# A change to a kernel

A Trainium2 kernel in Tile. Each change is traced through the code before it is run; then its result is given, and at the end why.

## The inputs

From the reference program:

~~~python
D_MODEL = 2048
BATCH = 1
SEQ = 256
DEPTH = 1
CHUNK = 64
Q_BLOCK = 128
D_PLE = 256
EPS = 1e-6
POOL_WIDTH = D_MODEL // 2
POOL_WINDOWS = (2, 4, 8, 16)
POOL_GROUPS = len(POOL_WINDOWS)
POOL_GROUP_WIDTH = POOL_WIDTH // POOL_GROUPS
V_HEAD = 128
MLA_HEADS = (D_MODEL // 2) // V_HEAD
MLA_WIDTH = MLA_HEADS * V_HEAD
QK_NOPE = 128
QK_ROPE = 64
QK_HEAD = QK_NOPE + QK_ROPE
Q_LORA = 512
KV_LORA = 512
ROPE_THETA = 10000.0
MIX_WIDTH = POOL_WIDTH + MLA_WIDTH
IN_COLS = POOL_WIDTH + Q_LORA + KV_LORA + QK_ROPE
PEER_HEADS = 8
PEER_NKEYS = 128
PEER_EXPERTS = PEER_NKEYS * PEER_NKEYS
PEER_DKEY = 256
PEER_HALF = PEER_DKEY // 2
PEER_TOPK = 16
PEER_TOK_BLOCK = 128
kernel_name = "hybrid_pool_mla_peer_ple"
_drawn_inputs = setup_inputs
def setup_inputs(seed: int = 0) -> dict:
    key = jax.random.key(seed)
    ks = jax.random.split(key, 24)
    f32 = jnp.float32
    def nrm(k, shape, scale):
        return jax.random.normal(k, shape, f32) * scale
    def gain(k, n):
        return 1.0 + 0.02 * jax.random.normal(k, (DEPTH, n), f32)
    x = jax.random.normal(ks[0], (BATCH, SEQ, D_MODEL), f32)
    p = jax.random.normal(ks[1], (DEPTH, BATCH, SEQ, D_PLE), f32)
    offs = jax.random.randint(ks[2], (BATCH, 1), 0, 4096, dtype=jnp.int32)
    positions = offs + jnp.arange(SEQ, dtype=jnp.int32)[None, :]
    return {
        "x": x,
        "p": p,
        "positions": positions,
        "mix_norm_gain": gain(ks[3], D_MODEL),
        "w_in": nrm(ks[4], (DEPTH, D_MODEL, IN_COLS), D_MODEL ** -0.5),
        "w_pool": nrm(ks[5], (DEPTH, POOL_GROUPS, POOL_GROUP_WIDTH, POOL_GROUP_WIDTH), POOL_GROUP_WIDTH ** -0.5),
        "pool_scale": 1.0 + 0.1 * jax.random.normal(ks[6], (DEPTH, POOL_WIDTH), f32),
        "q_lat_gain": gain(ks[7], Q_LORA),
        "kv_lat_gain": gain(ks[8], KV_LORA),
        "w_uq": nrm(ks[9], (DEPTH, Q_LORA, MLA_HEADS * QK_HEAD), Q_LORA ** -0.5),
        "w_ukv": nrm(ks[10], (DEPTH, KV_LORA, MLA_HEADS * (QK_NOPE + V_HEAD)), KV_LORA ** -0.5),
        "q_norm_gain": gain(ks[11], QK_HEAD),
        "k_norm_gain": gain(ks[12], QK_HEAD),
        "w_out": nrm(ks[13], (DEPTH, MIX_WIDTH, D_MODEL), MIX_WIDTH ** -0.5),
        "ffn_norm_gain": gain(ks[14], D_MODEL),
        "w_pq": nrm(ks[15], (DEPTH, D_MODEL, PEER_HEADS * PEER_DKEY), D_MODEL ** -0.5),
        "sub_k1": nrm(ks[16], (DEPTH, PEER_HEADS, PEER_NKEYS, PEER_HALF), PEER_HALF ** -0.5),
        "sub_k2": nrm(ks[17], (DEPTH, PEER_HEADS, PEER_NKEYS, PEER_HALF), PEER_HALF ** -0.5),
        "expert_u": nrm(ks[18], (DEPTH, PEER_EXPERTS, D_MODEL), D_MODEL ** -0.5),
        "expert_v": nrm(ks[19], (DEPTH, PEER_EXPERTS, D_MODEL), PEER_HEADS ** -0.5),
        "ple_norm_gain": gain(ks[20], D_MODEL),
        "w_ple_gate": nrm(ks[21], (DEPTH, D_MODEL, D_MODEL), D_MODEL ** -0.5),
        "w_ple_proj": nrm(ks[22], (DEPTH, D_PLE, D_MODEL), D_PLE ** -0.5),
    }
def setup_inputs(seed=0):
    import zlib
    import numpy as np
    out = dict(_drawn_inputs(seed))
    spreads = {}
    factors = {'mix_norm_gain': 3.13,
     'q_lat_gain': 8.0,
     'kv_lat_gain': 6.905,
     'q_norm_gain': 8.0,
     'k_norm_gain': 7.628,
     'ffn_norm_gain': 14.696,
     'ple_norm_gain': 64.0}
    for name, (base, spread) in spreads.items():
        noise = np.random.default_rng([zlib.crc32(name.encode()), seed]).standard_normal(out[name].shape)
        drawn = base * np.exp(spread * noise) if base else spread * noise
        out[name] = __import__('jax').numpy.asarray(drawn.astype(out[name].dtype))
    for name, factor in factors.items():
        out[name] = (out[name] * factor).astype(out[name].dtype)
    return out
~~~

## The kernel

This version passes the check below. Parts that the changes do not touch are left out, as marked.

~~~python
from collections import deque
import numpy as np
import concourse.bass as bass
import concourse.tile as tile
from concourse import mybir
F32 = mybir.dt.float32
F32R = mybir.dt.float32r
BF16 = mybir.dt.bfloat16
I32 = mybir.dt.int32
U32 = mybir.dt.uint32
AF = mybir.ActivationFunctionType
OP = mybir.AluOpType
AX = mybir.AxisListType
PSUM = bass.MemoryType.PSUM
DRAM = bass.MemoryType.DRAM
P = 128
T = 256
D = 2048
KT = D // P
EPS = 1e-6
NH = 8
NE = 128
# ... lines 23 to 29 stand in the diff
STAGES = (0, 96, 120, 128)
N0 = STAGES[1]
# ... lines 32 to 37 stand in the diff
ROPE_THETA = 10000.0
class Feed:
    def __init__(self, nc, pool, units, loads=2, splits=2, on_pool=()):
        self.nc, self.pool, self.units = nc, pool, units
        self.loads, self.splits, self.on_pool = loads, splits, on_pool
        self.raw = {}
        self.parts = [(u, i) for u, (_, cols, parts, _) in enumerate(units) for i in range(parts)]
        self.ready = deque()
        self.n_load = self.n_split = self.n_got = 0
        self.end = len(units)
    def load(self, upto):
        while self.n_load < min(upto + 1, self.end):
            src, cols, parts, by_part = self.units[self.n_load]
            if callable(src):
                self.raw[self.n_load] = src()
                self.n_load += 1
                continue
            raw = self.pool.tile([P, 2048], F32, name="raw", tag="raw")
            w = cols // parts
            if by_part:
                for i in range(parts):
                    self.nc.scalar.dma_start(raw[:, i * w:(i + 1) * w], src[:, i * w:(i + 1) * w])
            else:
                self.nc.sync.dma_start(raw[:, :cols], src)
            self.raw[self.n_load] = raw
            self.n_load += 1
    def split(self, upto):
        while self.n_split < min(upto + 1, len(self.parts)):
            u, i = self.parts[self.n_split]
            if u >= self.end:
                break
            self.load(u)
            _, cols, parts, _ = self.units[u]
            w = cols // parts
            r = self.raw[u][:, i * w:(i + 1) * w]
            hi = self.pool.tile([P, 1024], F32R, name="hi", tag="hi")
            lo = self.pool.tile([P, 1024], F32R, name="lo", tag="lo")
            self.nc.scalar.copy(hi[:, :w], r)
            eng = self.nc.gpsimd if self.n_split in self.on_pool else self.nc.vector
            eng.tensor_tensor(lo[:, :w], r, hi[:, :w].bitcast(F32), op=OP.subtract)
            self.ready.append((hi[:, :w], lo[:, :w], w))
            self.n_split += 1
    def get(self):
        u, _ = self.parts[self.n_got]
        self.load(u + self.loads)
        self.split(self.n_got + self.splits)
        self.n_got += 1
        return self.ready.popleft()
def emit(tc, a):
    nc = tc.nc
    pe, act, dve, pool, sp = nc.tensor, nc.scalar, nc.vector, nc.gpsimd, nc.sync
    def f32(x):
        return x.bitcast(F32)
    def open_pool(**kw):
        cm = tc.tile_pool(bufs=1, **kw)
        return cm, cm.__enter__()
    def close(*cms):
        for cm in cms:
            cm.__exit__(None, None, None)
    const_cm, const = open_pool(name="const")
    strm_cm = tc.tile_pool(name="stream", bufs=3)
    strm = strm_cm.__enter__()
    ps_cm = tc.tile_pool(name="ps", bufs=8, space=PSUM)
    psp = ps_cm.__enter__()
    dram_cm, dramp = open_pool(name="dram", space=DRAM)
    coefD = dramp.tile([ROWS + 1, T], F32, name="coefD")
    flag = const.tile([1, 1], I32, name="flag")
    s2_cm, s2 = open_pool(name="s2")
    def bank():
        return psp.tile([P, 512], F32, name="bank", tag="bank")
    units = []
    def unit(src, cols=2048, parts=2, by_part=False):
        units.append((src, cols, parts, by_part))
    for g in range(4):
        unit(a["w_in_q"][g], parts=4 if g == 0 else 2, by_part=g == 0)
    for c in range(2):
        for g in range(4):
            unit(a["w_in_kv"][c, g], 1152)
    for c in range(3):
        unit(a["w_uq"][c])
# ... lines 118 to 130 left out
    order = [(1, i) for i in range(EARLY)]
    for j in range(NE):
        unit(a["U"][j])
        if START <= j < START + BETWEEN:
# ... lines 135 to 139 left out
    todo = [[0, CAPS[0] - 1], [EARLY, CAPS[1]], [0, CAPS[2]]]
    total = [n - k for k, n in todo]
    while any(k < n for k, n in todo):
        c = max(range(3), key=lambda c: (todo[c][1] - todo[c][0]) / total[c])
        order.append((c, todo[c][0]))
        todo[c][0] += 1
    order.append((0, CAPS[0] - 1))
# ... lines 147 to 151 left out
    feed_v = Feed(nc, strm, [(lambda c=c, i=i: vst["load"](c, i), D, 2, False) for c, i in order[BETWEEN:]], loads=3,
                  on_pool=ON_POOL)
    side = deque()
    def hook(n=1):
        for _ in range(n):
            if side:
                side.popleft()()
    def flush():
        while side:
            side.popleft()()
# ... lines 162 to 168 left out
    def split(hi, lo, src):
        act.copy(hi, src)
        dve.tensor_tensor(lo, src, f32(hi), op=OP.subtract)
    def evac_scaled(dst, ps, scale):
        act.activation(dst, ps, AF.Copy, scale=scale)
    def tok_mm(kts, n, lhs, psl, after=None, t_major=False):
        lh, ll = lhs
        kts = list(kts)
        i = 0
        part = 0
        while i < len(kts):
# ... lines 180 to 192 left out
            (after or hook)(*((part,) if after else ()))
# ... lines 194 to 208 left out
    h = [fr.tile([P, D], F32, name=f"h{t}") for t in range(2)]
    f1_cm, f1 = open_pool(name="front1")
    gx = f1.tile([P, 64 + T], F32, name="gx", tag="qkr", bufs=2)
    sp.dma_start(gx, a["gains_x0"])
    warm = f1.tile([P, 512], F32, name="warm", tag="junk", bufs=2)[:, 0:8]
# ... lines 214 to 219 left out
    def load_x(g):
        xr = f1.tile([P, 4, T], F32, name="xr", tag="xr", bufs=2)
# ... lines 222 to 242 left out
    def rsqrt_mean(dst, ss, n, tmp_pool):
        w = dst.shape[-1]
        v = tmp_pool.tile([P, 8], F32, name="rs_v", tag="rs_v", bufs=4)
        dve.tensor_scalar(v[:, :w], ss, 1.0 / n, EPS, op0=OP.mult, op1=OP.add)
        pool.tensor_tensor(dst, v[:, :w], nhalf[:, :w], op=OP.pow)
    zp = [f1.tile([P, 1024], F32, name=f"zp{t}", tag="zp", bufs=2) for t in range(2)]
# ... lines 249 to 252 left out
    def junk(n, dt=F32):
        return f1.tile([P, 512], F32, name="junk", tag="junk", bufs=2)[:, :n]
# ... lines 255 to 266 left out
    tok_mm(range(KT), 512, (xH, xL), psl, after=after_q)
# ... lines 268 to 279 left out
    zrow = f1.tile([P, 512], F32, name="zrow", tag="junk", bufs=2)[0:1, :T]
# ... lines 281 to 289 left out
    zl = [f1.tile([P, 1024], F32, name=f"zl{t}", tag="xr", bufs=2) for t in range(2)]
# ... lines 291 to 293 left out
    def x_norm():
        for t in range(2):
            dve.tensor_reduce(ss1[:, t:t + 1], ssx[:, t, :], axis=AX.X, op=OP.add)
        rsqrt_mean(rstd1, ss1, D, f1)
# ... lines 298 to 317 left out
    def tables(t):
# ... lines 319 to 333 left out
        sincos.append(sc)
    side.append(lambda: lat_stats(0))
    for cb in range(4):
        side.append(lambda cb=cb: lat_T(cb))
    side.append(lambda: tables(0))
    side.append(lambda: tables(1))
    for t in range(2):
        for q in (0, 2):
            side.append(lambda t=t, q=q: (x_stats(t, q), x_stats(t, q + 1)))
    side.append(x_norm)
# ... lines 344 to 357 left out
    for cb in range(4, 8):
        side.append(lambda cb=cb: lat_T(cb))
    lat_norm(0)
    side.append(lambda: (lat_stats(1), kr_stats()))
    side.append(lambda: lat_norm(1))
# ... lines 363 to 370 left out
    qrT = f1.tile([P, 4, T], F32, name="qrT", tag="xr", bufs=2)
    krT = f1.tile([P, 4, T], F32, name="krT", tag="xr", bufs=2)
# ... lines 373 to 376 left out
    qkr = [f1.tile([P, 2, NH, 64], F32, name=f"qkr{t}", tag="qkr", bufs=2) for t in range(2)]
# ... lines 378 to 411 left out
    def k_rot(t):
        kr1 = f1.tile([P, 1, 64], F32, name="krope", tag="krope", bufs=2)
# ... lines 414 to 417 left out
    for t in range(2):
        side.extend([lambda t=t: q_stats(t, 0), lambda t=t: q_stats(t, 1), lambda t=t: q_norm(t),
# ... lines 420 to 440 left out
    for t in range(2):
        side.extend([lambda t=t: k_stats(t, 0), lambda t=t: k_stats(t, 1), lambda t=t: k_norm(t),
                     lambda t=t: k_rot(t)])
    for j in range(4):
        for which in range(2):
            side.append(lambda j=j, which=which: (head_T(j, True, which), head_T(j, False, which)))
# ... lines 447 to 460 left out
    def scores(j):
        sb = []
        for i in range(2):
# ... lines 464 to 474 left out
            sb.append((o0, o1))
        pp = f1.tile([P, 768], F32, name="pp", tag="qkr", bufs=2)
        for i in range(2):
            mx = f1.tile([P, 2], F32, name="mx", tag="mx", bufs=4)
            sm = f1.tile([P, 2], F32, name="sm", tag="sm", bufs=4)
            softmax(sb[i][0], pp[:, 384 * i:384 * i + P], mx[:, 0:1], sm[:, 0:1])
            softmax(sb[i][1], pp[:, 384 * i + P:384 * (i + 1)], mx[:, 1:2], sm[:, 1:2])
        probs[j] = pp
    pTs = {}
    def probs_T(j):
        pp = probs.pop(j)
        for i in range(2):
            pt = bank()
            for b in range(3):
                pe.transpose(pt[:, b * P:(b + 1) * P], pp[:, 384 * i + b * P:384 * i + (b + 1) * P], ident)
# ... lines 490 to 492 left out
    def heads_out(j):
# ... lines 494 to 501 left out
        split(yH[:, 8 + 2 * j:10 + 2 * j, :].rearrange("p a b -> p (a b)"),
# ... lines 503 to 506 left out
    for c in range(8):
# ... lines 508 to 511 left out
        split(dH[:, c, :], dL[:, c, :], pt[:, :T])
# ... lines 513 to 529 left out
    def w_out_half(half, n, after=None):
# ... lines 531 to 535 left out
    for j in range(4):
        def after_heads(part, j=j):
            if part == 1:
                probs_T(j)
            elif part == 3:
# ... lines 541 to 547 left out
    gt_cm, gt = open_pool(name="gt", side="right")
# ... lines 549 to 561 left out
    sel_cm, sel = open_pool(name="sel", side="right")
# ... lines 563 to 570 left out
    hd = dramp.tile([2, P, D], F32, name="hd")
# ... lines 572 to 589 left out
    for n in range(4):
        w_out_half(1, n)
        if n < 3:
            side.extend([lambda n=n: h_T(n, 0), lambda n=n: h_T(n, 1), lambda n=n: h_stats(n)])
    flush()
    def h_end(step):
# ... lines 596 to 598 left out
        else:
# ... lines 600 to 603 left out
            rsqrt_mean(rstd2, ss2, D, f2)
    ones = f2.tile([P, P], F32, name="ones")
    pool.memset(ones, 1.0)
    def make_R():
        pt = bank()
        for t in range(2):
            dg = f2.tile([P, P], F32, name="dg", tag="dg", bufs=2)
# ... lines 611 to 613 left out
    def make_xn(kt):
        dve.tensor_tensor(hg[:, kt, :], hg[:, kt, :], R, op=OP.mult)
        split(xnH[:, kt, :], xnL[:, kt, :], hg[:, kt, :])
# ... lines 617 to 624 left out
    def top16(vals, idx, src, n):
        rest = sel.tile([P, 256], F32, name="rest", tag="rest", bufs=2)
# ... lines 627 to 633 left out
    def select_pairs(t, hh):
        cand = sel.tile([P, TOPK, TOPK], F32, name="cand", tag="cand", bufs=2)
# ... lines 636 to 644 left out
    def lookup(t, half, h0):
        hs = slice(h0, h0 + 4)
        eq = sel.tile([P, 4 * TOPK, TOPK], F32, name="eq", tag="eq", bufs=1)
# ... lines 648 to 654 left out
    def gates(t):
        g = sel.tile([P, NH, TOPK], F32, name="g", tag="g", bufs=2)
        sm = sel.tile([P, NH], F32, name="gsm", tag="gsm", bufs=2)
# ... lines 658 to 682 left out
    def key_scores(j):
# ... lines 684 to 689 left out
        if j % 4 == 3:
# ... lines 691 to 694 left out
            for hh in (h0, h0 + 1):
                for t in range(2):
                    side.extend([lambda t=t, hh=hh: select_keys(t, hh, 0), lambda t=t, hh=hh: select_keys(t, hh, 1),
                                 lambda t=t, hh=hh: select_pairs(t, hh)])
    for j in range(16):
        ps = bank()
        def after_pq(part, j=j):
            if j == 0:
                h_end(0)
            else:
                key_scores(j - 1)
                hook()
        feat_mm(hgH, hgL, ps, after_pq)
        qp = f2.tile([P, T], F32, name="qp", tag="qp", bufs=2)
# ... lines 709 to 712 left out
        elif j == 1:
# ... lines 714 to 716 left out
            if j >= 14:
                make_xn(j)
    st = {"tiles": 0, "groups": 0, "wk": None, "CB": None, "n_used": 0, "n_list": 0, "oh": deque(),
          "pace": 0.0, "vp": None, "asked": 0, "due": deque()}
    cms = {}
    onehots = {}
    def open_wk():
        close(sel_cm)
        cms["wk"], st["wk"] = open_pool(name="wk", side="right")
        cms["B"], pB = open_pool(name="actB", side="right")
        st["CB"] = pB.tile([P, 64, T], F32, name="CB")
    def pairs(x):
        return x.rearrange("p t (i c) -> p t i c", c=2)
    def group_hots(g):
        wk = st["wk"]
        onehots[g] = []
        sh = [P, 2, 64, 2]
        for u in range(2):
            tk = 4 * g + 2 * u
            oo = wk.tile([P, 4, 2, P], BF16, name="oo", tag="oo", bufs=3)
            m1 = wk.tile([P, 2, P], BF16, name="m1", tag="m1")
            cols = iotab.rearrange("p (i c) -> p i c", c=2)[:, None].to_broadcast(sh)
            dve.tensor_tensor(pairs(m1), cols, e1T[:, tk:tk + 2, None, :].to_broadcast(sh), op=OP.is_equal)
            dve.tensor_tensor(pairs(oo[:, 3]), cols, e2T[:, tk:tk + 2, None, :].to_broadcast(sh), op=OP.is_equal)
            for k in range(2):
                (pool if k else dve).tensor_tensor(pairs(oo[:, k]), pairs(m1),
                                                   gT[:, k, tk:tk + 2, None, :].to_broadcast(sh), op=OP.mult)
            for i in range(2):
                evac_scaled(oo[:, 2, i], m1[:, i], gT2[:, tk + i:tk + i + 1])
                onehots[g].append((oo[:, 3, i], [oo[:, k, i] for k in range(3)]))
    def group(g):
        pt = bank()
        for i, (o2, o1) in enumerate(onehots.pop(g)):
            for k in range(3):
                pe.matmul(pt[:, i * P:(i + 1) * P], o2, o1[k], start=(k == 0), stop=(k == 2))
        pv = pt.rearrange("p (t i) -> p i t", t=4)
        ts = slice(4 * g, 4 * g + 4)
        for C, base in ((CA, 0), (st["CB"], 64)):
            m = min(max(st["tiles"] - base, 0), 64)
            if m > 0:
                dve.tensor_tensor(C[:, 0:m, ts], pv[:, base:base + m, :], C[:, 0:m, ts], op=OP.mult)
            if m < 64:
                act.copy(C[:, m:64, ts], pv[:, base + m:base + 64, :])
        st["groups"] += 1
    def u_done(j, ps):
        C = CA if j < 64 else st["CB"]
        dst = C[:, j % 64, :]
        c = 4 * st["groups"]
        if c < T:
            act.activation(dst[:, c:], ps[:, c:T], AF.Gelu_apprx_tanh)
        if c > 0:
            tmp = st["wk"].tile([P, T], F32, name="gl", tag="gl")
            act.activation(tmp[:, :c], ps[:, :c], AF.Gelu_apprx_tanh)
            dve.tensor_tensor(dst[:, :c], tmp[:, :c], dst[:, :c], op=OP.mult)
        st["tiles"] += 1
    coef_rows = (coefD[1:1 + P * N0, :].rearrange("(p i) t -> p i t", i=N0),
                 coefD[1 + P * N0:, :].rearrange("(p i) t -> p i t", i=NE - N0))
    spans = deque([(8 * i, 8 * i + 8) for i in range(15)] + [(120, 124), (124, 126), (126, 127), (127, 128)])
    def write_coefs(eng):
        lo, hi = spans.popleft()
        C, b = (CA, 0) if lo < 64 else (st["CB"], 64)
        rows, r = (coef_rows[0], 0) if lo < N0 else (coef_rows[1], N0)
        eng.dma_start(rows[:, lo - r:hi - r, :], C[:, lo - b:hi - b, :])
    def kept(n, name):
        return st["wk"].tile([P, n], F32, name=name, tag="oo", bufs=3)
    def ring(shape, dt, name):
        return st["vp"].tile(shape, dt, name=name, tag="lt", bufs=3)
    def used(lo, hi, b):
        if "used" not in st:
            ut = kept(512, "used")
            st["used"] = ut[:, 0:2 * P].rearrange("p (b i) -> p b i", b=2)
            st["k1"] = ut[:, 2 * P:3 * P].bitcast(BF16).rearrange("p (k c) -> p k c", c=2)
            pool.iota(st["k1"], pattern=[[1, P], [0, 2]], base=1, channel_multiplier=0,
                      allow_small_or_imprecise_dtypes=True)
        C, o = (CA, 0) if lo < 64 else (st["CB"], 64)
        tc.keep_in_program_order(dve.tensor_reduce(
            st["used"][:, b, lo:hi], C[:, lo - o:hi - o, b * P:(b + 1) * P], axis=AX.X, op=OP.max,
            apply_absolute_value=True))
        st["n_used"] = hi
    def open_vp():
# ... lines 797 to 803 stand in the diff
        st["cb"] = ct[:, 0:3 * P].rearrange("p (c i) -> p c i", c=3)
        st["tot"] = ct[:, 3 * P:6 * P].rearrange("p (c i) -> p c i", c=3)
        st["ones"], st["tri"] = ct[:, 6 * P:7 * P], ct[:, 7 * P:8 * P]
        pool.memset(st["cb"], 0.0)
        pool.memset(st["ones"], 1.0)
        pool.memset(st["tri"], 1.0)
        pool.affine_select(out=st["tri"], in_=st["tri"], compare_op=OP.is_gt, fill=0.0, base=0,
                           pattern=[[1, P]], channel_multiplier=-1)
        lt = kept(512, "lf")
        st["lf"] = lt[:, 0:2 * NL].rearrange("p (a n) -> p a n", a=2)
        st["lohi"] = lt[:, 2 * NL:2 * NL + 2 * P].bitcast(BF16).rearrange("p (a i c) -> p a i c", a=2, c=2)
    def classes(s):
        lo, hi = STAGES[s:s + 2]
        w = hi - lo
        m = st["used"][:, :, lo:hi]
        cf = ring([P, 2, P], F32, "cf")
        st["cf"] = [cf[:, 0, :w], m[:, 0], m[:, 1]]
        st["pos"] = cf[:, 1, :w]
        dve.tensor_scalar(m, m, 0.0, None, op0=OP.is_gt)
        dve.tensor_tensor(cf[:, 0, :w], m[:, 0], m[:, 1], op=OP.mult)
        dve.tensor_tensor(m, m, cf[:, 0:1, :w].to_broadcast([P, 2, w]), op=OP.subtract)
        dve.tensor_copy(st["cb"][:, 0, lo:hi], cf[:, 0, :w])
        dve.tensor_copy(st["cb"][:, 1:3, lo:hi], m)
    def totals(s):
        tt = bank()
        for c in range(3):
            pe.matmul(tt[:, c * P:(c + 1) * P], st["cb"][:, c], st["ones"], start=True, stop=True)
        act.copy(st["tot"].rearrange("p a b -> p (a b)"), tt[:, :3 * P])
    def ranks(s):
        lo, hi = STAGES[s:s + 2]
        st["rank"] = bank()
        for c in range(3):
            r = st["rank"][:, c * P:c * P + hi - lo]
            pe.matmul(r, st["tri"], st["cb"][:, c, lo:hi], start=True, stop=False)
            pe.matmul(r, st["tot"][:, c], st["tri"][:, lo:hi], start=False, stop=True)
    def places(s):
        lo, hi = STAGES[s:s + 2]
        w = hi - lo
        pos = st["pos"]
        okt = ring([P, 2, P], F32, "ok")
        ok, tmp = okt[:, 0, :w], okt[:, 1, :w]
        for c in range(3):
# ... lines 846 to 852 stand in the diff
            if c:
                dve.tensor_tensor(pos, pos, tmp, op=OP.add)
        dve.tensor_scalar(pos, pos, -1.0, None, op0=OP.add)
    def places2(s):
        lo, hi = STAGES[s:s + 2]
        w = hi - lo
        lt = ring([P, 2, P], I32, "lhi")
        lhi = lt[:, :, :w]
        dve.tensor_copy(lhi[:, 1], st["pos"])
        dve.tensor_single_scalar(lhi[:, 0], lhi[:, 1], P - 1, op=OP.bitwise_and)
        dve.tensor_single_scalar(lhi[:, 1], lhi[:, 1], 7, op=OP.arith_shift_right)
        dve.tensor_copy(st["lohi"][:, :, :w], lhi[:, :, :, None].to_broadcast([P, 2, w, 2]))
        st["list"] = bank()
    def places3(s):
        cf = st["cf"]
        dve.tensor_tensor(cf[1], cf[1], cf[2], op=OP.add)
# ... lines 869 to 876 stand in the diff
            sh = [P, 4, n // 2, 2]
# ... lines 878 to 884 stand in the diff
        dve.tensor_tensor(pairs(oh[:, 0]), pairs(oh[:, 0]),
# ... lines 886 to 894 stand in the diff
            st["n_list"] += 1
    def list_end(s):
        into_list(s)
        out = st["list"][:, :2 * NL].rearrange("p (a n) -> p a n", a=2)
        if s == 0:
            dve.tensor_copy(st["lf"], out)
        else:
            dve.tensor_tensor(st["lf"], out, st["lf"], op=OP.add)
    def indices(i):
        v1, i2 = st["lf"][:, 0, :NT], st["lf"][:, 1, :NT]
        rows = ring([P, 2, NT], F32, "rows")
        rv, rc = rows[:, 0], rows[:, 1]
        late = ring([P, NT], F32, "late")
        dve.scalar_tensor_tensor(rv, v1, float(P), i2, op0=OP.mult, op1=OP.add)
        dve.tensor_scalar(rv, rv, -float(P), 0.0, op0=OP.add, op1=OP.max)
        dve.tensor_scalar(late, i2, float(NE - 2 * N0), float((P - 1) * N0), op0=OP.mult, op1=OP.add)
        dve.scalar_tensor_tensor(late, v1, N0 + 0.5, late, op0=OP.is_gt, op1=OP.mult)
        dve.scalar_tensor_tensor(rc, i2, float(N0), v1, op0=OP.mult, op1=OP.add)
        dve.tensor_tensor(rc, rc, late, op=OP.add)
        for c in (1, 2):
            seg = rc[:, TILE0[c]:TILE0[c] + CAPS[c]]
            dve.tensor_scalar(seg, seg, 2.0, c - 1.0, op0=OP.mult, op1=OP.add)
        dve.tensor_copy(vst["idx"][i], rows)
    def set_flag():
        dve.tensor_reduce(over[:, 3:4], over[:, 0:3], axis=AX.X, op=OP.max)
        pt = bank()
        pe.matmul(pt[0:1, 0:1], over[:, 3:4], over[:, 3:4], start=True, stop=True)
# ... lines 922 to 931 stand in the diff
        return vst["idx"][0 if c == 1 and i < EARLY else 1][:, which, n:n + 1]
    def load_v(c, i):
        if vst["n"] < BETWEEN + 3 or vst["n"] % 2:
            raw = st["vp"].tile([P, D], F32, name="vraw", tag="vraw", bufs=3)
        else:
            raw = strm.tile([P, D], F32, name="raw", tag="raw")
        vst["n"] += 1
        pool.indirect_dma_start(out=raw, out_offset=None, in_=a["V"],
                                in_offset=bass.IndirectOffsetOnAxis(ap=row(c, i, 0), axis=0))
        return raw
    vst["load"] = load_v
    half_rows = coefD.rearrange("r (b t) -> (r b) t", b=2)
    def coef_load(c, i):
        w = T if c == 0 else P
        cr = st["vp"].tile([P, T], F32, name="cr", tag="cr", bufs=4)
        src = coefD if c == 0 else half_rows
        if c == 1 and i < EARLY:
            src = src[0:2 * (1 + P * N0), :]
        pool.indirect_dma_start(out=cr[:, :w], out_offset=None, in_=src,
                                in_offset=bass.IndirectOffsetOnAxis(ap=row(c, i, 1), axis=0))
        return cr[:, :w]
    def coef_split(cr):
        w = cr.shape[-1]
        ch = st["vp"].tile([P, T], F32R, name="ccH", tag="ccH", bufs=3)
        cl = st["vp"].tile([P, T], F32R, name="ccL", tag="ccL", bufs=3)
        split(ch[:, :w], cl[:, :w], cr)
        return ch, cl
    crs, ccs, acc = deque(), deque(), [None, None]
    turns = [[j for j, (c, _) in enumerate(order) if c in (0, t + 1)] for t in range(2)]
    def first_coefs():
        while spans[0][0] < STAGES[1]:
            write_coefs(sp)
        crs.extend(coef_load(*order[n]) for n in range(3))
    def last_tile(after):
        ch, cl = ccs.popleft()
        parts = [feed_v.get() for _ in range(2)]
        for t in range(2):
            ts = slice(t * P, (t + 1) * P)
            for n in range(4):
                vh, vl, _ = parts[n // 2]
                ns = slice(512 * (n % 2), 512 * (n % 2 + 1))
                mm3(acc[t][n], ch[:, ts], cl[:, ts], vh[:, ns], vl[:, ns], start=False, stop=True)
            after(t)
    def v_tile(n, f, after=lambda i: None):
        c = order[n][0]
        if n + 3 < NT:
            crs.append(coef_load(*order[n + 3]))
        if n == 0:
            ccs.append(coef_split(crs.popleft()))
        if crs:
            ccs.append(coef_split(crs.popleft()))
        ch, cl = ccs.popleft()
        for i in range(2):
            vh, vl, _ = f.get()
            for t in ((0, 1) if c == 0 else (c - 1,)):
                if acc[t] is None:
                    acc[t] = [bank() for _ in range(4)]
                ts = slice(t * P, (t + 1) * P) if c == 0 else slice(0, P)
                for q in range(2):
                    ns = slice(512 * q, 512 * (q + 1))
                    mm3(acc[t][2 * i + q], ch[:, ts], cl[:, ts], vh[:, ns], vl[:, ns],
                        start=(n == turns[t][0]), stop=(n == turns[t][-1]))
# ... lines 994 to 1000 stand in the diff
    for j in range(NE):
        ps = bank()
        if j == 0:
            def after_u0(part):
                key_scores(15)
            feat_mm(xnH, xnL, ps, after_u0)
            close(f2_cm, f_cm)
            cms["A"], pA = open_pool(name="actA")
            CA = pA.tile([P, 64, T], F32, name="CA")
            for t in range(2):
                side.append(lambda t=t: decode(t))
                for half in range(2):
                    for h0 in (0, 4):
                        side.append(lambda t=t, half=half, h0=h0: lookup(t, half, h0))
                side.append(lambda t=t: gates(t))
                side.append(lambda t=t: slots_T(t))
            side.append(open_wk)
            side.append(lambda: group_hots(0))
            for g in range(64):
                side.append(lambda g=g: group(g))
                if g + 1 < 64:
                    side.append(lambda g=g: group_hots(g + 1))
        else:
            feat_mm(xnH, xnL, ps, u_hook)
        u_done(j, ps)
        if st["groups"] == 64:
            while st["asked"] < 120 and st["asked"] + 8 <= j + 1:
                for b in range(2):
                    side.append(lambda lo=st["asked"], b=b: used(lo, lo + 8, b))
                st["asked"] += 8
                if st["asked"] in STAGES:
                    st["due"].append(STAGES.index(st["asked"]) - 1)
            if j % 2 == 0 and spans[0][1] + 2 <= st["tiles"]:
                write_coefs(sp)
            if st["vp"] is None and spans[0][0] >= 64 and st["n_used"] >= 64:
                open_vp()
            if st["vp"] is not None and st["due"]:
                s = st["due"].popleft()
                side.extend(stage_tasks(s))
                if s == 0:
                    side.extend([lambda: indices(0), first_coefs])
        if j == NE - 2:
            side.extendleft(lambda b=b: used(120, 127, b) for b in range(2))
        u_hook()
        if START <= j < START + BETWEEN:
            v_tile(j - START, feed, lambda i: u_hook() if i else None)
    flush()
    feed.load(held - 1)
# ... lines 1049 to 1055 stand in the diff
    def proj(n, between=lambda: None):
        psl = [bank(), bank()]
        wh, wl, _ = feed.get()
        for kt in range(2):
            for t in range(2):
                ts, ns = slice(t * P, (t + 1) * P), slice(512 * kt, 512 * (kt + 1))
                mm3(psl[t], pH[:, kt, ts], pL[:, kt, ts], wh[:, ns], wl[:, ns], start=kt == 0, stop=kt == 1)
            if kt == 0:
                between()
        for t in range(2):
            yield lambda t=t: act.copy(pp[t][:, 512 * n:512 * (n + 1)], psl[t])
# ... lines 1067 to 1092 stand in the diff
        h2 = [pl.tile([P, D], F32, name=f"h2{t}") for t in range(2)]
        for t in range(2):
# ... lines 1095 to 1111 stand in the diff
            feed.load(held + 1)
    def tail(acc, pl, h2, last, filler):
        sse = pl.tile([P, 2, 4], F32, name="sse")
        ss3 = pl.tile([P, 2], F32, name="ss3")
        rstd3 = pl.tile([P, 2], F32, name="rstd3")
        gH = s2.tile([P, KT, T], F32R, name="gH", tag="yH")
        gL = s2.tile([P, KT, T], F32R, name="gL", tag="yL")
        def add_values(n, ts=range(2)):
            for t in ts:
                hs = h2[t][:, 512 * n:512 * (n + 1)]
                dve.tensor_tensor(hs, acc[t][n], hs, op=OP.add)
        def h2_stats(n):
            for t in range(2):
                jk = pl.tile([P, 512], F32, name="junk3", tag="junk3", bufs=2)
                act.activation(jk, h2[t][:, 512 * n:512 * (n + 1)], AF.Square, accum_out=sse[:, t, n:n + 1])
        def h2_T(n):
            pts = [bank(), bank()]
            for half, pt in enumerate(pts):
                for i in range(2):
                    kt = 4 * n + 2 * half + i
                    for t in range(2):
                        pe.transpose(pt[:, i * T + t * P:i * T + (t + 1) * P], h2[t][:, kt * P:(kt + 1) * P], ident)
            for i in range(2):
                for half, pt in enumerate(pts):
                    kt = 4 * n + 2 * half + i
                    split_scaled(gH[:, kt, :], gL[:, kt, :], pt[:, i * T:(i + 1) * T], g_ple[:, kt:kt + 1])
        def rstd():
            for t in range(2):
                dve.tensor_reduce(ss3[:, t:t + 1], sse[:, t, :], axis=AX.X, op=OP.add)
            rsqrt_mean(rstd3, ss3, D, pl)
        steps = [lambda: h2_T(1), lambda: (add_values(2), h2_stats(0)), lambda: h2_T(2),
                 lambda: (add_values(3), h2_stats(1)), lambda: h2_T(3), lambda: (h2_stats(2), h2_stats(3)),
                 rstd, lambda: None]
        in_order = tc.manual_schedule(engines={mybir.EngineType.PE, mybir.EngineType.DVE, mybir.EngineType.Activation})
        in_order.__enter__()
        last(add_values)
        h2_T(0)
        filler()
        for n in range(4):
            psl = [bank(), bank()]
            tok_mm(range(KT), 512, (gH, gL), psl, t_major=n == 3,
                   after=(lambda part: steps[part]()) if n == 0 else None)
            if n == 0:
                in_order.__exit__(None, None, None)
            for t in range(2):
                for q in range(2 if n == 3 else 1):
                    w = 256 if n == 3 else 512
                    o = pl.tile([P, 512], F32, name="o", tag="o", bufs=4)[:, :w]
                    cs = slice(512 * n + w * q, 512 * n + w * (q + 1))
                    act.activation(o, psl[t][:, w * q:w * (q + 1)], AF.Sigmoid, scale=rstd3[:, t:t + 1])
                    dve.tensor_tensor(o, o, pp[t][:, cs], op=OP.mult)
                    dve.tensor_tensor(o, o, h2[t][:, cs], op=OP.add)
                    (sp if n == 3 and t == 1 and q == 1 else act).dma_start(a["out"][t * P:(t + 1) * P, cs], o)
    def last_adds(add_values):
        def after(t):
            if t == 0:
                feed.split(feed.n_got)
            for n in range(2):
                add_values(n, [t])
            if t == 1:
                feed.split(feed.n_got + 1)
        last_tile(after)
    tail(acc, pl, h2, last_adds, lambda: proj_all(3))
    close(e_cm)
    def all_values():
        fb_cm, fb = open_pool(name="fb", side="right")
        zero = fb.tile([P, 512], F32R, name="zero")
        wide = fb.tile([P, 512], F32, name="wide")
        pool.memset(wide, 0.0)
        act.copy(zero, wide)
        acc = [[bank() for _ in range(4)] for _ in range(2)]
        for t in range(2):
            for n in range(4):
                pe.matmul(acc[t][n], zero[:, :P], zero, start=True, stop=False)
        Vt = a["V"].rearrange("(i p) d -> i p d", p=P)
        for rows, i0 in ((coef_rows[0], 0), (coef_rows[1], N0)):
            with tc.For_i(0, rows.shape[1], 1) as j:
                raw = fb.tile([P, D], F32, name="fraw")
                sp.dma_start(raw, Vt[bass.ds(j + i0, 1)].rearrange("i p d -> p (i d)"))
                cr = fb.tile([P, T], F32, name="fcr")
                sp.dma_start(cr, rows[:, bass.ds(j, 1), :].rearrange("p i t -> p (i t)"))
                vh = fb.tile([P, D], F32R, name="fvh")
                vl = fb.tile([P, D], F32R, name="fvl")
                split(vh, vl, raw)
                ch = fb.tile([P, T], F32R, name="fch")
                cl = fb.tile([P, T], F32R, name="fcl")
                split(ch, cl, cr)
# ... lines 1199 to 1208 left out
    with tc.If(n_over > 0):
# ... lines 1210 to 1212 left out
        for n in range(4):
            for g in range(4):
                again.append((a["w_gate"][n, g], 2048, 2, False))
# ... lines 1216 to 1221 left out
    close(cms["V"], cms["wk"], gt_cm, s2_cm, dram_cm, ps_cm, strm_cm, const_cm)
# ... lines 1223 to 1229 left out
    return np.ascontiguousarray(m.reshape(4, 2, P, T).transpose(2, 1, 0, 3), dtype=np.float32)
# ... lines 1231 to 1269 left out
def kernel(**inputs):
# ... lines 1271 to 1277 left out
    aps["out"] = nc.dram_tensor("out_h", (T, D), F32, kind="ExternalOutput").ap()
    with tile.TileContext(nc, schedule_with_timeline_sim=True) as tc:
        with tc.manual_schedule(engines={mybir.EngineType.SP}):
            emit(tc, aps)
    r = _run(nc, [{f"in_{k}": v for k, v in arrays.items()}], core_ids=[0])
    return r.results[0]["out_h"].reshape(1, T, D)
~~~

## The check

Each version is built for the chip and then run in the instruction-level simulator with its race detector on. The run must end, and the outputs must be finite and agree with the reference within bounds. A version can fail by a data race, a semaphore race, a deadlock, NaN or inf, wrong values, a read of memory that it has not written, or a refusal by the build. The simulator fills memory that was never written with NaN and refuses most reads of bytes that still belong to an earlier tile. Tile gives a tile its slot at its first write; tiles of one tag take their slots in the order in which the code first writes them, while other ready work may be reordered; a deadlock over slots is found when the kernel is built.

## Change 1, to the kernel above

~~~diff
--- before.py
+++ after.py
@@ -23,7 +23,7 @@
 TOPK = 16
 NEG = -3.0e38
 MASK = -1.0e30
-CAPS = (33, 32, 32)
+CAPS = (32, 32, 32)
 TILE0 = (0, CAPS[0], CAPS[0] + CAPS[1])
 NT = sum(CAPS)
 ROWS = NE * P
@@ -32,6 +32,7 @@
 EARLY = 17
 BETWEEN = 11
 START = 116
+H2 = 21
 ON_POOL = (1, 2)
 NL = NT + NT % 2
 WINDOWS = (2, 4, 8, 16)
@@ -797,7 +798,8 @@
         close(cms["A"])
         cms["V"], vp = open_pool(name="vp")
         st["vp"] = vp
-        st["pr"] = vp.tile([P, 2 * T], F32, name="pr")
+        st["pp"] = [vp.tile([P, D], F32, name=f"pp{t}") for t in range(2)]
+        st["pr"] = st["pp"][1][:, :2 * T]
         sp.dma_start(st["pr"], a["pT"])
         vst["idx"] = [vp.tile([P, 2, NT], I32, name=f"idx{i}") for i in range(2)]
         ct = kept(512, "ct").bitcast(BF16)
@@ -846,7 +848,7 @@
             r = st["rank"][:, c * P:c * P + w]
             cf = st["cf"][c]
             dve.scalar_tensor_tensor(ok, r, CAPS[c] * P - 0.5, cf, op0=OP.is_lt, op1=OP.mult)
-            if c == 1 and s == len(STAGES) - 2:
+            if c == 1 and s > 0:
                 dve.scalar_tensor_tensor(ok, r, EARLY * P - 0.5, ok, op0=OP.is_gt, op1=OP.mult)
             dve.tensor_tensor(cf, cf, ok, op=OP.subtract)
             dve.scalar_tensor_tensor(tmp if c else pos, r, TILE0[c] * P + 1.0, ok, op0=OP.add, op1=OP.mult)
@@ -869,8 +871,7 @@
         dve.tensor_tensor(cf[1], cf[1], cf[0], op=OP.add)
         dve.tensor_reduce(over[:, s:s + 1], cf[1], axis=AX.X, op=OP.max)
     def columns(s, k):
-        if s < 2:
-            into_list(s)
+        into_list(s, 1)
         j = k - STAGES[s]
         lohi = st["lohi"]
         def among(a, n):
@@ -878,7 +879,7 @@
             return (iotab[:, :n].rearrange("p (i c) -> p i c", c=2)[:, None].to_broadcast(sh),
                     a[:, :, None, :].to_broadcast(sh))
         ol = ring([P, 4, P], BF16, "ol")
-        oh = st["vp"].tile([P, 2, 4, NL], BF16, name="oh", tag="oh", bufs=2)
+        oh = st["vp"].tile([P, 2, 4, NL], BF16, name="oh", tag="oh", bufs=3)
         dve.tensor_tensor(pairs(ol), *among(lohi[:, 0, j:j + 4], P), op=OP.is_equal)
         dve.tensor_tensor(pairs(oh[:, 0]), *among(lohi[:, 1, j:j + 4], NL), op=OP.is_equal)
         dve.tensor_scalar(oh[:, 1], oh[:, 0], i2col, None, op0=OP.mult)
@@ -886,9 +887,9 @@
                           st["k1"][:, k:k + 4, None, :].to_broadcast([P, 4, NL // 2, 2]), op=OP.mult)
         for i in range(4):
             st["oh"].append((ol[:, i], oh[:, :, i]))
-    def into_list(s):
+    def into_list(s, keep=0):
         out = st["list"][:, :2 * NL].rearrange("p (a n) -> p a n", a=2)
-        while st["oh"]:
+        while len(st["oh"]) > 4 * keep:
             ol, oh = st["oh"].popleft()
             k = st["n_list"]
             pe.matmul(out, ol, oh, start=(k == STAGES[s]), stop=(k == STAGES[s + 1] - 1))
@@ -922,10 +923,10 @@
         dve.tensor_copy(flag, pt[0:1, 0:1])
     def stage_tasks(s):
         lo, hi = STAGES[s:s + 2]
-        out = [lambda f=f: f(s) for f in (classes, totals, ranks, places, places2, places3)]
+        out = [lambda f=f: f and f(s) for f in (classes, None, totals, None, ranks, None, places, places2, places3)]
         for k in range(lo, hi, 4):
             out.append(lambda k=k: columns(s, k))
-        out.append(lambda: list_end(s))
+        out += [lambda: None, lambda: list_end(s)]
         return out
     def row(c, i, which):
         n = TILE0[c] + i
@@ -994,7 +995,7 @@
             after(i)
     CA = None
     def u_hook(*_):
-        st["pace"] += 1.75 if st["wk"] and st["groups"] < 64 else 1.0
+        st["pace"] += 1.75 if st["wk"] and st["groups"] < 64 else 1.25
         while st["pace"] >= 1.0:
             hook()
             st["pace"] -= 1.0
@@ -1049,7 +1050,7 @@
     while spans:
         write_coefs(sp)
     vp = st["vp"]
-    pp = [vp.tile([P, D], F32, name=f"pp{t}") for t in range(2)]
+    pp = st["pp"]
     pH = vp.tile([P, 2, T], F32R, name="pH")
     pL = vp.tile([P, 2, T], F32R, name="pL")
     split(pH.rearrange("p a b -> p (a b)"), pL.rearrange("p a b -> p (a b)"), st["pr"])
@@ -1067,26 +1068,14 @@
     def proj_all(n):
         for f in proj(n):
             f()
-    s = len(STAGES) - 2
     feed_v.load(2)
-    in_order = tc.manual_schedule(engines={mybir.EngineType.PE, mybir.EngineType.DVE, mybir.EngineType.Activation})
-    in_order.__enter__()
-    proj_all(0)
     for b in range(2):
         used(127, 128, b)
-    classes(s)
-    out = list(proj(1, lambda: totals(s)))
-    feed_v.split(0)
-    for f in out:
-        f()
-    out = list(proj(2, lambda: ranks(s)))
-    places(s)
-    places2(s)
-    feed_v.split(1)
-    columns(s, 120)
-    columns(s, 124)
-    for f in out:
-        f()
+    for n in range(3):
+        proj_all(n)
+        feed_v.split(n)
+    side.extend(stage_tasks(2))
+    side.append(lambda: indices(1))
     close(cms["B"])
     e_cm, pl = open_pool(name="ple", side="right")
     def load_h2(pl):
@@ -1095,17 +1084,10 @@
             sp.dma_start(h2[t], hd[t])
         return h2
     for j in range(BETWEEN, NT - 1):
-        v_tile(j, feed_v)
-        if j == BETWEEN:
-            list_end(s)
-            indices(1)
-        elif j == EARLY + 8:
-            places3(s)
-        elif j == NT // 2:
+        v_tile(j, feed_v, lambda i: hook())
+        if j == NT // 2:
             set_flag()
-        if j == EARLY:
-            in_order.__exit__(None, None, None)
-        if j == EARLY + 4:
+        if j == H2:
             h2 = load_h2(pl)
         elif j == NT - 6:
             feed.end = len(units)
~~~

### Trace

1. Hunks in order.
- `CAPS` (32,32,32): `TILE0`=(0,32,64), `NT`=96, `NL`=96; touches `order`, `idx`, `lf`, `oh`.
- `H2 = 21`: new constant.
- `open_vp`: `pp[0..1]` are created here; `pr` becomes `pp[1][:, :512]`.
- `places`: the EARLY filter for class 1 covers s=1 and s=2.
- `columns`: `into_list(s, 1)` for every stage; tag `oh` gets 3 slots.
- `into_list(keep)`: leaves 4·keep entries queued; touches tags `lt`, `oh` and the `list` bank.
- `stage_tasks`: four empty tasks added.
- `u_hook`: pace 1.0 becomes 1.25.
- `pp = st["pp"]`.
- The inline stage 2 and its manual schedule are removed; `feed_v.split(0..2)` follows each proj; stage 2 and `indices(1)` go on `side`.
- V loop: `hook()` after each half tile; the inline `list_end`, `indices(1)` and `places3` are gone; `load_h2` at `H2`.

2. `order`. Entries 0..16 are (1,i). `total`=[31,15,32]; all three ratios are 1.0 at the start, and `max` returns the first, c=0. So `order[17]`=(0,0). The length is 17+78+1=96=`NT`. `row` returns `vst["idx"][0 if c == 1 and i < EARLY else 1]`, so entries 17 onward use `idx[1]`.

3. Alias `pr`/`pp[1]`. Could proj overwrite `pT` before it is split? The DMA writes `pp[1][:, :512]`; `split(pH…, pL…, st["pr"])` reads it on ACT and DVE; `proj_all(0)` then writes `pp[1][:, 0:512]` by `act.copy`. It is one tile and the split stands first in the code, so the write-after-read dependency is tracked on it. Space: `pr` frees 2048 B; `oh` goes from 2×1568 to 3×1536 = 4608 B, a rise of 1472 B. The pool shrinks slightly.

4. `into_list` with keep=1, stage 0. columns(0): queue 0→4. columns(4): 4>4 is false, queue 8. columns(8): pops 4, adds 4. At each new `ol`/`oh` the oldest has its matmuls emitted, so at most 3 are live against 3 slots of `lt` and 3 of `oh`. `cf`, `ok` and `lhi` have their last reads in `places3`, `places` and `places2`, all before the first `columns`. `list_end` calls `into_list(s)` with keep=0 and drains the queue, so `n_list` reaches `STAGES[s+1]`; `start` at k=lo and `stop` at k=hi−1 stay paired.

5. Stage 0 timing. `v_tile(0)` at j=116 pops `crs`, which `first_coefs` fills. Old queue: 2 `used` + 6 + 24 + 1 + 2 = 35 tasks at one per hook call. New queue: 2 + 9 + 24 + 2 + 2 = 39 tasks at 1.25, which takes 32 calls. `first_coefs` therefore runs no later than before. The number of hook calls in `feat_mm` is in lines left out, but the comparison does not need it.

6. `places` filter. Class-1 entries of stage 1 with rank below 17·128 now stay in `cf`, and `places3` turns them into `over[:, 1]`, which selects the fallback. This alters only the flag; no new operand appears.

7. `feed_v.split(n)`, tag `hi`/`lo`, 3 slots. Each `proj_all(n)` consumes one part before `feed_v.split(n)` writes one, so three V parts are held on entry to the loop, and `v_tile(11)` consumes them. Whether the fourth proj part is split early depends on `held` and `feed.end`, set in lines left out.

8. Stage 2 schedule. `flush()` has emptied `side`. `stage_tasks(2)` gives 9 + 2 + 2 = 13 tasks, and `indices(1)` is the 14th. `after(i)` stands inside `for i in range(2)`, so each tile runs two tasks:
- j=11: classes, empty
- j=12: totals, empty
- j=13: ranks, empty
- j=14: places, places2
- j=15: places3, columns(120)
- j=16: columns(124), empty
- j=17: list_end, indices(1)

9. Who writes `idx[1]` before its first read? The only writer is `dve.tensor_copy(vst["idx"][i], rows)` in `indices`; `open_vp` creates the tile and does not fill it. `indices(0)` writes the other tile. `indices(1)` is emitted at the very end of `v_tile(17)`.
Readers: `v_tile` begins with `crs.append(coef_load(*order[n + 3]))`. At n=11, 12, 13 this takes entries 14, 15, 16, on `idx[0]`. At n=14 it takes `order[17]`=(0,0), so `row(0, 0, 1)` is `idx[1][:, 1, 0:1]`, the offset operand of `pool.indirect_dma_start`. Only six of the 14 tasks have been emitted at that point.
The V feed does the same: `feed_v` has `loads=3`, unit u is `order[11+u]`, and the first `get()` of n=14 has u=3 and calls `load(6)`, which is `load_v(0, 0)` reading `idx[1][:, 0, 0:1]`. Tiles n=15, 16, 17 repeat this for entries 18, 19, 20.
The old code ran `indices(1)` at `j == BETWEEN` = 11, three tiles ahead of this read; that line is removed. Eight gathers now stand before the write in the code, so the dependency recorded is read-then-write, and the gathers use bytes that nothing has written as row offsets into `coefD`, `half_rows` and `V`. This holds on every schedule.

10. PSUM banks, 8 slots. `acc[0]` holds 4. `tt` (j=12) and `rank` (j=13–14) fit in the other 4 and are released by `act.copy` and `places`. With keep=1 neither `columns` call pops an entry, so the `list` bank is first written in `list_end` at j=17, i=0, after `acc[1][0..1]`: 7 banks. `acc[1][2]` takes the eighth; `acc[1][3]` waits for the `list` bank, which the DVE add into `lf` releases without needing `idx[1]`. No cycle forms there.

11. Does `indices(1)` waiting on the eight gathers close a cycle? The gather for entry 20 needs a `vraw`/`raw` or `cr` slot, freed by the splits of earlier tiles, which need `hi`/`ccH` slots, freed by the matmuls of tiles up to 17. Those need only the bank of step 10. The chain ends without passing through `indices(1)`, and with the manual schedule removed, PE, DVE and ACT are not pinned to code order there.

12. Remaining moves. `places3(2)` writes `over[:, 2]` at j=15, before `set_flag` at j=48. `close(cms["B"])` follows the last `used(127, 128, b)`, and `classes(2)` reads only `used`, which lives in `wk`. `H2`=21 equals the old `EARLY + 4`, so the `hd` loads keep their place on SP.

13. Weighing. Steps 3–7 and 10–12 show no fault in the printed lines. Step 9 shows a certain one: `idx[1]` is read by the gathers of tiles 17–20 before its only write. Wrong or non-finite values in `acc` would come later than that read. The Trainium skill does not say how a builder treats a tile read before its first write, so a refusal at build time is the lesser possibility. The forecast is a failure at the first gather of n=14, by a read of unwritten memory or an out-of-bounds offset taken from it.

Verdict before the run: it reads memory that it has not written, or goes out of bounds (chance of passing: 4 in 100).

### Result

The version read memory that it had not written, or went out of bounds.

~~~text
RuntimeError: Attempt to read data for sbuf tensor idx1_10704 (id: 1289) accessed memory that's potentially conflicting with
  - CA_3820 (line 1010, 
~~~

## Trying a fix

Step 9 found this fault. The message's `idx1_10704` is `idx[1]`, read at n=14 with six of 14 tasks emitted; `CA_3820` (line 1010) is the earlier tile whose bytes `vp` likely reuses. The message is cut after that line. `indices(1)` must come before `v_tile(14)`.

~~~diff
--- before.py
+++ after.py
@@ -1085,5 +1085,5 @@
         return h2
     for j in range(BETWEEN, NT - 1):
-        v_tile(j, feed_v, lambda i: hook())
+        v_tile(j, feed_v, lambda i: hook(3))
         if j == NT // 2:
             set_flag()
~~~

Three tasks per half tile run all 14 by the first half of j=13: tasks 13 and 14 are `list_end` and `indices(1)`, before `coef_load` and `load(6)` of n=14. Until j=17 only `acc[0]` is live, so its four banks plus `tt`, `rank` and `list` make at most seven of eight. The `lt` ring keeps its order. A second fault in left-out lines, or one hidden by this early stop, remains the main risk. Chance of passing: 77 in 100.

The patched version passed the check.

The patched version passed the check, though not on a chip: with `indices(1)` in the first half of j=13, the refused read is gone. The patch cures the fault: the gathers that read `idx[1]` now wait for its write, where before the write waited for eight of them. It gives up the two-tasks-per-tile spacing. "must come before `v_tile(14)`" holds only while `EARLY` is 17, and no line guards that link. The bank count is not proven separately, nor is each hunk.

## Why change 1 failed

A tile's only write has to stand in the code before its first read. Here the number of `side` tasks run per half tile sets the write, and `EARLY` less the three tiles of prefetch sets the read. This follows from the code. Before the change, `indices(1)` at `j == BETWEEN` protected these reads.

A chip would be harmed too (not run): stale bytes would serve as row offsets, giving wrong rows, and the Trainium skill, "Debugging Trainium Hangs", says a DMA to an invalid address can abort.

The trace in hindsight. Steps 8 and 9 decided it; the counts of both hold.

Step 6 is false in "This alters only the flag": `ok` also multiplies into `pos`, so those entries get place −1 and are left out of the list.

Step 7 is false in "`v_tile(11)` consumes them": it makes two `get()` calls, and `v_tile(12)` takes the third part.

Step 9 is false in "bytes that nothing has written": only `idx[1]` had not written them; an earlier tile, whose pool was closed before `vp` opened, had.

The result settles step 13's doubt: the build accepted the kernel, and the simulator refused the read.

Step 2 took `order` as unchanged by left-out lines; steps 5 and 7 declared their own left-out lines. The trace named no second fault, and the patched version showed none.

To carry over. When an inline producer is moved onto a task queue drained a fixed number of tasks per loop trip, count the trip at which its write is emitted. Compare that with the first reader's trip, including the prefetch distance (`n + 3`, `loads=3`), and recheck the constant (`EARLY`) that sets that first read.
